# Hyena long convolution and neighborhood attention step with gating and layer norm

A Trainium2 kernel in Tile, and a series of changes to it. Each change is traced through the code, then its result is given.

Weight tiles come in by DMA as `raw` tiles (two slots) and are split into a rounded high part and a low remainder under the tags `wh` (two slots) and `wl` (three slots), which the tensor engine multiplies in three passes. `hand_over` projects the first values, queries and keys and starts the first gates, while the last long convolution and `attention_setup` are woven in beside it. The remaining query, key, gate and mixing weights form 21 pairs: `pair_tile` replaces each pair by seven half-size products, with `high` and `low` preparing the weights four products ahead and `spare` holding intermediate halves. Under `tc.manual_schedule` the loop over the eight entries of `HEADS`, called heads below, interleaves `mains(j)`, which makes these products, with `attend(j)`, which computes scores, softmax and values. Waits between engines and the handing on of slots follow from each tile's accesses.

## The kernel

This version passes the check below. Parts that the changes do not touch are left out, as marked.

~~~python
import math
from contextlib import ExitStack
import numpy as np
import concourse.bass as bass
import concourse.tile as tile
from concourse import mybir
from concourse._compat import with_exitstack
F32 = mybir.dt.float32
F32R = mybir.dt.float32r
AF = mybir.ActivationFunctionType
ALU = mybir.AluOpType
PSUM = bass.MemoryType.PSUM
D = 1024
LP = 128
LS = 512
NK = 8
NT = 640
HALF = 320
PC = 0
SC = 128
B7, B01 = slice(128, 192), slice(192, 320)
GAP = SC + 1
NG = LP + 1 + LS
ALPHA = 2.0 ** 0.25
LN_EPS = 1e-5
DECAY0 = float(np.float32(1.0) + np.float32(0.05))
BIG = 1e30
T_Q, T_K, T_V, T_GA, T_MH, T_MA, T_BH, T_BA, T_WO = 32, 40, 48, 56, 64, 72, 80, 88, 96
PACKS = (
# ... lines 30 to 33 left out
KP = slice(768, 896)
KWIN = ((0, 320), (64, 448), (320, 704), (448, 768))
TWIN = ((0, 320), (320, 704), (320, 704), (704, 1024))
@with_exitstack
def tile_hyena_natten_step(ctx: ExitStack, tc: tile.TileContext, a, o):
    nc = tc.nc
    P = 128
    def f(ap):
        return ap.bitcast(F32)
# ... lines 43 to 47 left out
    last = []
    def load_to(dst, src):
        ins = nc.sync.dma_start(dst, src)
        last[:] = [ins]
        if pinned[0]:
            tc.keep_in_program_order(ins)
    def weave(main, side, n_main, n_side):
        done, taken = 0, 0
        for _ in main:
            done += 1
            while taken * n_main < done * n_side:
                if next(side, StopIteration) is StopIteration:
                    break
                taken += 1
        for _ in side:
            pass
# ... lines 64 to 70 left out
    const = left.enter_context(tc.tile_pool(name="const", bufs=1))
    wp = left.enter_context(tc.tile_pool(name="wp", bufs=2))
    yhp = left.enter_context(tc.tile_pool(name="yhp", bufs=1))
    hp = right.enter_context(tc.tile_pool(name="hp", bufs=1, side="right"))
    ps_mm = ctx.enter_context(tc.tile_pool(name="ps_mm", bufs=4, space=PSUM))
    ps_ax = ctx.enter_context(tc.tile_pool(name="ps_ax", bufs=4, space=PSUM))
    def aux(name):
        return ps_ax.tile([P, 512], F32, tag="aux", name=name)
    def acc(name):
        return ps_mm.tile([P, 512], F32, tag="mm", name=name)
    def split(dst_h, dst_l, src, eng=None):
        hi = nc.scalar.activation(dst_h, src, AF.Copy)
        return hi, (eng or nc.vector).tensor_tensor(dst_l, src, f(dst_h), op=ALU.subtract)
    def row(pool, tag, name, dt=F32, bufs=NK + 1, n=NT):
        return pool.tile([P, NT + 4 if tag == "yh" else NT], dt, tag=tag, bufs=bufs, name=name)[:, :n]
    out = {"x0": {}}
    dram = ctx.enter_context(tc.tile_pool(name="dram", bufs=1, space=bass.MemoryType.DRAM))
    yh_d, ya_d, mh_d, ma_d, yu_d = (dram.tile([NK, P, NT], F32, tag=t, name=t) for t in ("yh_d", "ya_d", "mh_d", "ma_d", "yu_d"))
    v_d = dram.tile([4, P, 1280], F32, tag="v_d", name="v_d")
    tok_d = dram.tile([16, P, NT], F32, tag="tok_d", name="tok_d")
    def load_pack(i):
        pack = const.tile([P, sum(n for _, n in PACKS[i])], F32, tag=f"pack{i}", name=f"pack{i}")
        load_to(pack[:], a[f"pack{i}"])
        c0 = 0
        for name, n in PACKS[i]:
            out[name] = pack[:, c0 : c0 + n]
            c0 += n
    load_pack(0)
    cc, sel = out["cc"], out["sel"]
    bss = const.tile([P, 2, NK], F32, tag="bss", name="bss")
    class Rows:
        def __init__(self, tag, name):
            self.most = hp.tile([P, NK - 2, NT], F32R, tag=tag, name=name)
            self.pair = hp.tile([P, 2, NT], F32R, tag=tag + "p", name=name + "p")
        def __getitem__(self, at_):
            every, k, *rest = at_
            k0 = k.start if isinstance(k, slice) else k
            t, d = (self.most, 0) if k0 < 2 else (self.pair, 2) if k0 < 4 else (self.most, 2)
            return t[(every, slice(k.start - d, k.stop - d) if isinstance(k, slice) else k - d, *rest)]
    hH, hL = Rows("hH", "hH"), Rows("hL", "hL")
    st = const.tile([P, NK, 32], F32, tag="st", name="st")
    early, raws, banks = {}, {}, {}
    def wraw(i):
        raws[i] = wp.tile([P, 1024], F32, tag="raw", name=f"raw{i}")
        load_to(raws[i][:], a["wall"][i])
    def wtile(i, eng=None, dst=None, width=P):
        if i in early:
            return early.pop(i)
        if i not in raws:
            wraw(i)
        if dst is None:
            wh = wp.tile([P, 1024], F32R, tag="wh", name=f"wh{i}")
            wl = wp.tile([P, 1024], F32R, tag="wl", bufs=3, name=f"wl{i}")
            dst = [wh[:]], [wl[:]]
        raw, n = raws.pop(i), 1024 // len(dst[0])
        if eng == "dma":
            (wh,), (wl,) = dst
            nc.scalar.activation(wl, raw[:], AF.Copy, scale=-1.0)
            nc.gpsimd.dma_start(wl, a["wall"][i], accum_op=ALU.add)
            nc.scalar.activation(wh, raw[:], AF.Copy)
        else:
            for j, (wh, wl) in enumerate(zip(*dst)):
                split(wh, wl, raw[:, n * j : n * j + n], eng)
        return [[w[c // n][:, c % n : c % n + width] for c in range(0, 1024, width)] for w in dst]
    def mm3(out, lh, ll, rh, rl, start=True, stop=True):
        nc.tensor.matmul(out, lh, rh, start=start, stop=False, skip_group_check=True)
        nc.tensor.matmul(out, lh, rl, start=False, stop=False, skip_group_check=True)
        nc.tensor.matmul(out, ll, rh, start=False, stop=stop, skip_group_check=True)
# ... lines 139 to 160 left out
    hyc = hy.enter_context(tc.tile_pool(name="hyc", bufs=1, side="right"))
    hid = hyc.tile([P, 640], F32R, tag="hid", name="hid")
    hw = hy.enter_context(tc.tile_pool(name="hw", bufs=1, side="right"))
    hwa_stack = ctx.enter_context(ExitStack())
    hwa = hwa_stack.enter_context(tc.tile_pool(name="hwa", bufs=1))
    def temp(tag, name, bufs=1):
        return hw.tile([P, NT], F32, tag=tag, bufs=bufs, name=name)
# ... lines 168 to 170 left out
    MAGIC = 12582912.0
# ... lines 172 to 199 left out
    nc.gpsimd.memset(st[:], 0.0)
    def ada(ch, ps, raw):
        load_to(raw, a["wada"][ch])
        for t in range(2):
# ... lines 204 to 209 left out
    def prologue():
# ... lines 211 to 230 left out
        th0 = const.tile([P, 2 * NK], F32, tag="th0", name="th0")
        spare = const.tile([P, 1], F32, tag="spare", name="spare")
# ... lines 233 to 240 left out
        for k in range(NK):
            psa = aux(f"adaT{k}")
            wt = hw.tile([P, 2048], F32, tag="XWFXWFXW"[k], name=f"ada{k}")
# ... lines 244 to 246 left out
            row_ = hwa.tile([P, 2 * P], F32, tag="fb", bufs=2, name=f"row{k}")
# ... lines 248 to 267 left out
            mod = const.tile([P, 2, 2], F32, tag="mod", bufs=4, name=f"mod{k}")
# ... lines 269 to 272 left out
            hx = hwa.tile([P, NT], F32, tag="cv", bufs=2, name=f"hx{k}")
# ... lines 274 to 284 left out
            elif k == 7:
                w9 = hw.tile([P, 2, 1024], F32R, tag="X", name="w9")
                early[9] = wtile(9, dst=([w9[:, 0]], [w9[:, 1]]))
                load_filter(0)
                out["dft"] = hw.tile([P, 2560], F32, tag="F", name="draw")
# ... lines 290 to 294 left out
    dftH = hyc.tile([P, 2, 5, 2, P], F32R, tag="dftH", name="dftH")
    dftL = hyc.tile([P, 2, 5, 2, P], F32R, tag="dftL", name="dftL")
    ndH = hyc.tile([P, 2, P], F32R, tag="ndH", name="ndH")
    ndL = hyc.tile([P, 2, P], F32R, tag="ndL", name="ndL")
# ... lines 299 to 310 left out
    def load_decay(q, cls):
        pre[q, cls] = hwa.tile([P, 256], F32, tag="dec", bufs=2, name=f"dec{q}_{cls}")
        load_to(pre[q, cls][:], a["decay"][:, q, cls])
    def load_filter(q):
        pre[q] = hwa.tile([P, 512], F32, tag="sd", bufs=2, name=f"w3_{q}")
# ... lines 316 to 318 left out
    def filter_spectrum(q):
# ... lines 320 to 322 left out
        w3h = hwa.tile([P, 512], F32R, tag="w3h", name=f"w3h_{q}")
        w3l = hwa.tile([P, 512], F32R, tag="w3l", name=f"w3l_{q}")
        w3s = hwa.tile([P, 2, 256], F32, tag="fb", bufs=2, name=f"w3s_{q}")
# ... lines 326 to 334 left out
        hyd = out[f"hyd{q}"] = const.tile([P, 2], F32, tag="hyd", bufs=2, name=f"hyd{q}")
        nc.vector.scalar_tensor_tensor(hyd[:], pb0[:, :2], -DECAY0, out["hyd"][:, 2 * q : 2 * q + 2], op0=ALU.mult, op1=ALU.add)
        def src(cls):
# ... lines 338 to 344 left out
            sd = hwa.tile([P, 2, 256], F32, tag="fb", bufs=2, name=f"sd{q}_{cls}")
            nc.vector.tensor_tensor(sd[:], two(ps[:]), dec[:].unsqueeze(1).to_broadcast([P, 2, 256]), op=ALU.mult)
            sh = hw.tile([P, 2, 256], F32R, tag="shl", bufs=4, name=f"sh{q}_{cls}")
            sl = hw.tile([P, 2, 256], F32R, tag="shl", bufs=4, name=f"sl{q}_{cls}")
# ... lines 349 to 352 left out
        x = hw.tile([P, 10, 256], F32, tag="F", name=f"F{q}")
# ... lines 354 to 391 left out
    N_FILTER = 11
    zss = []
    for i in range(2):
        zs = hwa.tile([P, 644], F32, tag=f"zs{i}", name=f"zs{i}")
# ... lines 396 to 422 left out
    CS = (slice(0, HALF), slice(HALF, NT))
    def gate(th, p, one=1.0):
        nc.vector.scalar_tensor_tensor(th, th, one, p[:, :HALF], op0=ALU.add, op1=ALU.mult)
    def gate_tile(i, dst, eng=None):
# ... lines 427 to 430 left out
    def quarter_head(q):
        us = []
        out[f"u{q}"] = us
        for i in range(2):
            n = 2 * q + i
            u = hw.tile([P, NG + 1], F32, tag="u", bufs=4, name=f"u{n}")
            x1 = hwa.tile([P, NG + 1], F32, tag="cv", bufs=2, name=f"x1_{n}")
# ... lines 438 to 450 left out
    def quarter_tail(q):
        for i in range(2):
            n = 2 * q + i
            out["x0"][n] = row(yhp, "yh", f"x0_{n}", n=NG + 1)
            yield from conv_tile(16 + n, out["x0"][n])
            gate_conv(n)
            yield
    def long_conv(q):
        us, F, ident = out[f"u{q}"], out[f"F{q}"], out["ident"]
        def src(cls):
            ps = aux(f"ut{q}_{cls}")
            for i in range(2):
                s = us[i][:, GAP + cls : NG : 4] if cls < 4 else us[i][:, :LP]
                nc.tensor.transpose(ps[:, i * P : i * P + P], s, ident)
            uh = hw.tile([P, 256], F32R, tag="uhl", bufs=4, name=f"uh{q}_{cls}")
            ul = hw.tile([P, 256], F32R, tag="uhl", bufs=4, name=f"ul{q}_{cls}")
            split(uh[:], ul[:], ps[:, :256])
            return (uh[:], ul[:]), (uh[:], ul[:])
        X = hw.tile([P, 10, 256], F32, tag="X", name=f"X{q}")
        e = hw.tile([P, 4, 256], F32, tag="e", name=f"e_X{q}")
        plus = hw.tile([P, 4, 256], F32, tag="plus", name=f"pl_X{q}")
        minus = hw.tile([P, 4, 256], F32, tag="minus", name=f"mi_X{q}")
        for g in range(2):
            srcs = [src(2 * g), src(2 * g + 1)]
            yield
            pc = aux(f"c{g}_X{q}")
            psn = aux(f"s{g}_X{q}")
            for i in range(2):
                dft_pair((pc[:, 256 * i : 256 * i + 256], psn[:, 256 * i : 256 * i + 256]), 2 * g + i, *srcs[i])
            if g == 0:
                nc.scalar.activation(e[:, 0:2], two(pc[:]), AF.Copy)
                nc.scalar.activation(e[:, 2:4], two(psn[:]), AF.Copy)
            else:
                nc.vector.tensor_tensor(plus[:, 0:2], e[:, 0:2], two(pc[:]), op=ALU.add)
                nc.vector.tensor_tensor(minus[:, 0:4:3], e[:, 0:2], two(pc[:]), op=ALU.subtract)
                nc.vector.tensor_tensor(plus[:, 2:4], e[:, 2:4], two(psn[:]), op=ALU.add)
                nc.vector.tensor_tensor(minus[:, 1:3], e[:, 2:4], two(psn[:]), op=ALU.subtract)
            yield
        s4 = src(4)
        pp = aux(f"p_X{q}")
        dft_pair((pp[:, 0:256], pp[:, 256:512]), 4, *s4)
        nc.scalar.activation(X[:, 4:10:5], two(pp[:]), AF.Copy)
        nc.vector.tensor_tensor(X[:, 0:6:5], plus[:, 0:4:2], plus[:, 1:4:2], op=ALU.add)
        nc.vector.tensor_tensor(X[:, 1:7:5], plus[:, 0:4:2], plus[:, 1:4:2], op=ALU.subtract)
        yield
        nc.vector.tensor_tensor(X[:, 2:9:6], minus[:, 0:2], minus[:, 2:4], op=ALU.add)
        nc.vector.tensor_tensor(X[:, 3:8:4], minus[:, 0:2], minus[:, 2:4], op=ALU.subtract)
        yield
        W = hw.tile([P, 10, 256], F32, tag="W", name=f"W{q}")
        nc.vector.tensor_tensor(W[:, 0:5], X[:, 0:5], F[:, 5:10], op=ALU.mult)
        nc.vector.tensor_tensor(W[:, 5:10], X[:, 5:10], F[:, 0:5], op=ALU.mult)
        yield
        nc.vector.tensor_tensor(X[:], X[:], F[:], op=ALU.mult)
        yield
        R = out[f"R{q}"] = X
        out[f"W{q}"] = W
        nc.vector.tensor_tensor(R[:, 0:5], X[:, 0:5], X[:, 5:10], op=ALU.subtract)
        nc.vector.tensor_tensor(R[:, 5:10], W[:, 0:5], W[:, 5:10], op=ALU.add)
        yield
    def long_conv_back(q):
        us, ident, hyd, R, W = out[f"u{q}"], out["ident"], out[f"hyd{q}"], out[f"R{q}"], out[f"W{q}"]
        ab = hw.tile([P, 4, 256], F32, tag="plus", name=f"ab{q}")
        gd = hw.tile([P, 4, 256], F32, tag="minus", name=f"gd{q}")
        nc.vector.tensor_tensor(ab[:, 0:2], R[:, 0:6:5], R[:, 1:7:5], op=ALU.add)
        nc.vector.tensor_tensor(gd[:, 0:2], R[:, 2:8:5], R[:, 3:9:5], op=ALU.add)
        yield
        pq = W
        nc.vector.tensor_tensor(pq[:, 0:6:5], ab[:, 0:2], gd[:, 0:2], op=ALU.add)
        nc.vector.tensor_tensor(pq[:, 2:8:5], ab[:, 0:2], gd[:, 0:2], op=ALU.subtract)
        yield
        nc.vector.tensor_tensor(ab[:, 2:4], R[:, 0:6:5], R[:, 1:7:5], op=ALU.subtract)
        nc.vector.tensor_tensor(gd[:, 2], R[:, 7], R[:, 8], op=ALU.subtract)
        nc.vector.tensor_tensor(gd[:, 3], R[:, 2], R[:, 3], op=ALU.subtract)
        yield
        nc.vector.tensor_tensor(pq[:, 3:7:3], ab[:, 2:4], gd[:, 2:4], op=ALU.add)
        nc.vector.tensor_tensor(pq[:, 1:9:7], ab[:, 2:4], gd[:, 2:4], op=ALU.subtract)
        yield
        ye = hw.tile([P, 4, 256], F32, tag="e", name=f"ye{q}")
        yp = hw.tile([P, 256], F32, tag="minus", name=f"yep{q}")
        for g, rs_ in enumerate(((0, 2), (1, 3), (4,))):
            pb = aux(f"yb{q}_{g}")
            dst = ye[:, 2 * g : 2 * g + 2] if g < 2 else yp[:]
            for i, r in enumerate(rs_):
                s = pq[:, r : r + 6 : 5] if r < 4 else R[:, 4:10:5]
                ph = hw.tile([P, 2, 256], F32R, tag="shl", bufs=4, name=f"ph{q}_{r}")
                pl = hw.tile([P, 2, 256], F32R, tag="shl", bufs=4, name=f"pl{q}_{r}")
                split(ph[:], pl[:], s)
                for c in range(2):
                    mm3(
                        pb[:, i * 256 : i * 256 + 256], dftH[:, 1, r, c, :], dftL[:, 1, r, c, :],
                        ph[:, c], pl[:, c], start=(c == 0), stop=(c == 1),
                    )
            nc.scalar.activation(dst, two(pb[:]) if g < 2 else pb[:, :256], AF.Copy)
            yield
        outp = aux(f"yp{q}")
        for i in range(2):
            nc.tensor.transpose(outp[:, i * P : i * P + P], yp[:, i * P : i * P + P], ident)
        for i in range(2):
            up = us[i][:, :LP]
            nc.vector.scalar_tensor_tensor(
                up, up, hyd[:, i : i + 1], outp[:, i * P : i * P + P], op0=ALU.mult, op1=ALU.add
            )
        for i in range(2):
            n = 2 * q + i
            oy = aux(f"y{n}")
            for j, r in enumerate((0, 2, 1, 3)):
                nc.tensor.transpose(oy[:, r * P : r * P + P], ye[:, j, i * P : i * P + P], ident)
            uv = us[i][:, GAP:NG].rearrange("p (m r) -> p r m", r=4)
            nc.vector.scalar_tensor_tensor(
                uv, uv, hyd[:, i : i + 1], oy[:].rearrange("p (r m) -> p r m", r=4), op0=ALU.mult, op1=ALU.add
            )
            gate_conv(n)
            yield
    def values(m, home=None):
        w = [wtile(T_V + 2 * m + i, "dma", width=256) for i in range(2)]
        ps = [acc(f"v{m}_{i}") for i in range(2)]
        def passes(k):
            wh, wl = w[k // 4][0][k % 4], w[k // 4][1][k % 4]
            return ((hH, wh, k == 0, False), (hL, wh, False, False), (hH, wl, False, k == NK - 1))
        for half in range(2):
            ks = range(4 * half, 4 * half + 4)
            for k in ks:
                for x, wk, first, last in passes(k):
                    for t in range(4):
                        nc.tensor.matmul(
                            ps[t // 2][:, t % 2 * 256 : t % 2 * 256 + 256], x[:, k, P * t : P * t + P], wk,
                            start=first and t % 2 == 0, stop=last, skip_group_check=True,
                        )
                yield
            if half:
                parts = [ps[0][:], ps[1][:]]
            else:
                pe = acc(f"ve{m}")
            for k in ks:
                for x, wk, first, last in passes(k):
                    nc.tensor.matmul(pe[:, :256], x[:, k, P * 4 :], wk, start=first, stop=last, skip_group_check=True)
            yield
        if home is None:
            v = out[f"v{m}"] = slot(m, "v", f"v{m}")
            for c, p in ((0, parts[0]), (512, parts[1]), (1024, pe[:, :256])):
                nc.scalar.activation(v[:, c : c + p.shape[-1]], p, AF.Copy)
        else:
            for i, p in enumerate(parts):
                v = hwa.tile([P, NG + 1], F32, tag="cv", bufs=2, name=f"v{m}_{i}")
                nc.scalar.activation(v[:, :512], p, AF.Copy)
                nc.scalar.activation(v[:, 512:640], pe[:, 128 * i : 128 * i + 128], AF.Copy)
                nc.sync.dma_start(home[m][:, 512 * i : 512 * i + 512], v[:, :512])
                nc.sync.dma_start(home[m][:, 1024 + 128 * i : 1152 + 128 * i], v[:, 512:640])
                if i == 0:
                    nc.sync.dma_start(o["new_v"][:, m * 256 : m * 256 + 256], v[:, :256])
            yield
            return
        nc.sync.dma_start(o["new_v"][:, m * 256 : m * 256 + 256], v[:, :256])
        yield
    def reload_values(m):
        out[f"v{m}"] = slot(m, "v", f"v{m}")
        load_to(out[f"v{m}"][:], v_d[m])
    N_VALUES = 11
    N_CONV, N_BACK = 10, 9
    SUMS = ("t2", "t3", "t1", "t4")
# ... lines 611 to 643 left out
    def braid(x, y):
        gens = [x, y]
        while gens:
            for g in list(gens):
                if next(g, StopIteration) is StopIteration:
                    gens.remove(g)
                else:
                    yield
    def chain(*gens):
        for g in gens:
            yield from g
# ... lines 655 to 662 left out
    sums = chain(token_sums(0), token_sums(1))
    def along(main, side, every):
        for i, _ in enumerate(main):
            if i % every == 0:
# ... lines 667 to 676 left out
    PS_ = slice(PC, PC + LP)
    SLOT = dict(q=NT, ql=NT, k=896, kl=896, v=5 * 256)
    def slot(j, tag, name, dt=F32):
        pool = out["slots_l" if j % 2 == 0 else "slots_q" if tag[0] == "q" else "slots_r"]
        return pool.tile([P, SLOT[tag]], dt, tag=tag, name=name)
    def whole(t):
        return t
# ... lines 684 to 687 left out
    def q_half(j, hf, src, then=at_once):
# ... lines 689 to 700 left out
        then(lows)
    def queries(j):
        for hf, p in enumerate((yield from proj(T_Q + j, eng="dma"))):
            q_half(j, hf, p[:, :HALF])
        yield
    def cached_keys(j):
        raw = out[f"ck{j}"] = const.tile([P, 196], F32, tag="pack1", name=f"ck{j}")[:, :P]
        load_to(raw, a["ck"][j])
    def k_half(j, hf, src, sign=1.0, then=at_once):
# ... lines 710 to 712 left out
        parts = (
            ((slice(128, 192), whole, src[:, :64]), (slice(320, 832), heads_of, two(src[:, 64:HALF]))) if hf else
            ((slice(704, 768), whole, src[:, B7]), (slice(0, 128), whole, src[:, B01]), (KP, whole, src[:, PS_]))
        )
        for cs, shape, x in parts:
            nc.scalar.activation(shape(k[:, cs]), x, AF.Copy, scale=sign)
        if not hf:
            kp = const.tile([P, P], F32, tag="kp", name=f"kp{j}")[:]
            nc.scalar.activation(kp, src[:, PS_], AF.Copy, scale=sign)
            nc.sync.dma_start(o["new_kT"][j], kp)
            raw = out[f"ck{j}"]
            nc.scalar.activation(heads_of(k[:, 192:704]), raw.unsqueeze(1).to_broadcast([P, 2, P]), AF.Copy)
        def lows():
            for cs, shape, x in parts:
                nc.vector.scalar_tensor_tensor(shape(kl[:, cs]), x, sign, f(shape(k[:, cs])), op0=ALU.mult, op1=ALU.subtract)
            if not hf:
                for cs in (slice(192, 320), slice(448, 576)):
                    nc.vector.tensor_tensor(kl[:, cs], raw, f(k[:, cs]), op=ALU.subtract)
        then(lows)
    def keys(j):
        cached_keys(j)
        for hf, p in enumerate((yield from proj(T_K + j, eng="dma"))):
            k_half(j, hf, p[:, :HALF])
        yield
    def hand_over():
        yield from quarter_tail(3)
        hwa_stack.close()
        out["slots_l"] = left.enter_context(tc.tile_pool(name="slots_l", bufs=1))
        out["slots_q"] = left.enter_context(tc.tile_pool(name="slots_q", bufs=1))
        yield from chain(values(0), queries(0), keys(0))
        out["slots_r"] = left.enter_context(tc.tile_pool(name="slots_r", bufs=1))
        yield from chain(queries(1), keys(1))
        reload_values(1)
        wraw(T_GA)
        wraw(T_GA + 1)
        load_pair(0)
        yield from gate_a(0)
        load_pair(1)
        for g in range(AHEAD - 1):
            if g == 1:
                sum1(0)
            high(g)
            low(g)
        yield from gate_a(1)
        scratch()
    tail = ctx.enter_context(ExitStack())
    ac = ctx.enter_context(ExitStack())
    edges, biases = {}, {}
    def attention_setup():
        nonlocal at, sp, tp
        hy.close()
        sp = ac.enter_context(tc.tile_pool(name="sp", bufs=1, side="right"))
        tp = left.enter_context(tc.tile_pool(name="tp", bufs=1))
        homes = iter([(tp, "tr", 4)] * 4 + [(sp, "tr", 3)] * 3 + [(yhp, "yh", NK + 1)])
        at = ac.enter_context(tc.tile_pool(name="at", bufs=1, side="right"))
        for name in SUMS:
            if name == "t1":
                biases[0] = [bias_tile(h) for h in range(2)]
            for r in range(2):
                for i in range(2):
                    pool, tag, bufs = (yhp, "yh", NK + 1) if r == 0 else next(homes)
                    t = row(pool, tag, f"{name}_{r}{i}", F32R, bufs)
                    tok[name][i].append(t)
                    load_to(f(t), tok_d[4 * SUMS.index(name) + 2 * r + i])
        spare.append(sp.tile([P, HALF], F32, tag="yu", name="yu")[:])
        for b, c in ((0, 0), (3, 320)):
            for h in range(2):
                edges[b, h] = at.tile([P, 384], F32, tag=f"edge{b}{h}", name=f"edge{b}{h}")
                nc.gpsimd.memset(edges[b, h][:, c : c + 64], 0.0)
        yield
    at = sp = tp = None
    queue, time = [], [0]
    spare = []
    def scratch():
        for t in (hH, hL):
            for k in range(2):
                load_to(f(t[:, k, HALF:]), f(t[:, 2 + k, :HALF]))
        for tag in ("hHp", "hLp"):
            t = hp.tile([P, 2, NT], F32, tag=tag, name=f"spare_{tag}")
            spare.extend(t[:, k, c] for k in range(2) for c in CS)
    def later(fn, n=1):
        queue.append((time[0] + n, fn))
    def tick():
        time[0] += 1
        due = [fn for t, fn in queue if t <= time[0]]
        queue[:] = [x for x in queue if x[0] > time[0]]
        for fn in due:
            fn()
    def drain():
        while queue:
            tick()
    tok = {t: [[], []] for t in SUMS}
    def bias_tile(hd):
        tm = at.tile([P, 1024], F32, tag="tm", bufs=4, name=f"tm{hd}")
        load_to(tm[:], a["bias"][hd])
        return tm
    def score(dst, j, qs, ks):
        q, ql, k, kl = (out[f"{t}{j}"] for t in ("q", "ql", "k", "kl"))
        for i, (x, y) in enumerate(((q, k), (ql, k), (q, kl))):
            for h in range(2):
                nc.tensor.matmul(dst[h], x[rows(h), qs], y[rows(h), ks], start=i == 0, stop=i == 2, skip_group_check=True)
    def scores(j, b, s):
        lo, hi = KWIN[b]
        score([t[:, : hi - lo] for t in s], j, blk(2 * b, 2), slice(lo, hi))
    LIVE = (slice(64, 384), slice(0, 384), slice(0, 384), slice(0, 320))
    def probs(ns, ss):
        sm = at.tile([P, 3, 6], F32, tag="sm", bufs=3, name=f"sm{ns[0]}")
        todo = []
        for i, n in enumerate(ns):
            j, b = divmod(n, 4)
            lo, hi = TWIN[b]
            ps = [
                edges[b, h] if b in (0, 3) else at.tile([P, 384], F32, tag="p", bufs=4, name=f"p{j}_{h}_{b}") for h in range(2)
# ... lines 826 to 829 left out
        pp = at.tile([P, 2, P], F32, tag="pp", bufs=2, name=f"pp{j}") if b == 0 else None
        head[j].setdefault("pp", pp)
        def reduced(part):
            def run():
                for pv, s_, t_, c in part:
                    nc.vector.tensor_tensor_reduce(
                        pv, s_, t_, -1.0, 3.0e38, ALU.add, ALU.min, accum_out=sm[:, 0, c : c + 1]
                    )
            return run
        def powers(part):
            def run():
                for pv, _, _, c in part:
                    nc.scalar.activation(
                        pv, pv, AF.Exp, scale=-1.0, bias=sm[:, 0, c : c + 1], accum_out=sm[:, 1, c : c + 1]
                    )
            return run
        def prompt(stage):
            def run():
                for h in range(2):
                    s_, c = ss[ns[0]][h][:, 384:512], 4 + h
                    if stage == 0:
                        nc.vector.tensor_reduce(sm[:, 0, c : c + 1], s_, axis=mybir.AxisListType.X, op=ALU.max, negate=True)
                    else:
                        nc.scalar.activation(
                            pp[:, h], s_, AF.Exp, scale=1.0, bias=sm[:, 0, c : c + 1], accum_out=sm[:, 1, c : c + 1]
                        )
            return run
# ... lines 857 to 871 left out
    CHUNKS = (
# ... lines 873 to 877 left out
    def transposed(j, b, ps, pp, delay):
# ... lines 879 to 881 left out
        for h in range(2):
# ... lines 883 to 887 left out
            ptS = at.tile([P, 512], F32, tag="pts", bufs=4, name=f"pts{j}_{h}_{b}")
# ... lines 889 to 894 left out
    def block_scores(n, s):
        j, b = divmod(n, 4)
        if b == 0:
            cv = at.tile([P, P], F32, tag="cacheV", bufs=2, name=f"cv{j}")
# ... lines 899 to 905 left out
    def gated(j, o_, *spans):
        def run():
            yo = tp.tile([P, P], F32, tag="yo", bufs=3, name=f"yo{j}")
            c0 = 0
            for cols in spans:
                n = cols.stop - cols.start
                nc.vector.tensor_tensor(yo[:, c0 : c0 + n], out[f"sg{j}"][:, cols], o_[:, c0 : c0 + n], op=ALU.mult)
                (nc.scalar if j == 7 else nc.sync).dma_start(ya_d[j][:, cols], yo[:, c0 : c0 + n])
                c0 += n
# ... lines 915 to 926 left out
    def tiled(i):
# ... lines 928 to 941 left out
        if ns:
            probs(ns, ss)
            if ns[0] % 4 == 0 and ns[0] // 4 + 1 < NK:
                biases[ns[0] // 4 + 1] = [bias_tile(2 * (ns[0] // 4) + 2 + h) for h in range(2)]
    def turned(i):
        for n in (2 * i - 2, 2 * i - 1):
            j, b = divmod(n, 4)
            st_ = head[j]
            st_["t", b] = transposed(j, b, st_[b], st_["pp"] if b == 2 else None, 1 + n % 2)
    def attend(j):
        for i in range(2 * j, 2 * j + 2 if j < 7 else 2 * j + 4):
            tiled(i)
            yield
            if 0 < i < 17:
                turned(i)
                yield
    N_ATT = 4
    def gate_a(j):
        out[f"sg{j}"] = sg = at.tile([P, NT], F32, tag="sg", bufs=2, name=f"sg{j}")
        yield from gate_tile(T_GA + j, sg[:], "dma")
        yield
    def operand(name):
        if name in tok:
            return lambda i, k: tok[name][i][k // 2][:, HALF * (k % 2) : HALF * (k % 2) + HALF]
        i0, j = int(name[1]) - 1, int(name[2]) - 1
        if name == "b11":
            return lambda i, k: (hH, hL)[i][:, k % 2, CS[k // 2]]
        return lambda i, k: (hH, hL)[i][:, 4 * i0 + k, CS[j]]
    ORDER = ("b11", "t2", "t3", "t1", "b21", "t4", "b22")
    RING = ("wl", "wl", "wh", "wl", "wh")
    SIGN = (1.0, -1.0)
    AHEAD = 4
    made, sums_, rings = {}, {}, {}
    def load_pair(p):
        if p >= len(pairs):
            return
        i0, i1 = pairs[p]
        wall = a["wall"]
        ra = wp.tile([P, 1024], F32, tag="raw", name=f"ra{p}")
        rb = sp.tile([P, 1024], F32, tag="rb", bufs=2, name=f"rb{p}")
        s2 = sp.tile([P, 512], F32, tag="s", bufs=3, name=f"s2_{p}")[:]
        load_to(ra[:], wall[i0])
        load_to(rb[:], wall[i1])
        load_to(s2, wall[i0][:, :512])
        a11, a12, s3, a22 = (r[:, 512 * h : 512 * h + 512] for r in (ra, rb) for h in range(2))
        nc.gpsimd.dma_start(s2, wall[i1][:, :512], accum_op=ALU.add)
        nc.gpsimd.dma_start(s3, wall[i1][:, 512:], accum_op=ALU.add)
        sums_[p] = [a11, None, s2, s3, a12, a22, None]
    def sum1(p):
        s_ = sums_[p]
        s_[1] = s_[6] = sp.tile([P, 512], F32, tag="s", bufs=3, name=f"s1_{p}")[:]
        nc.vector.tensor_tensor(s_[1], s_[2], s_[5], op=ALU.add)
# ... lines 994 to 996 left out
    def high(g):
        if g < 7 * len(pairs):
            tag = RING[g % 5]
            made[g] = wp.tile([P, 2, 512], F32R, tag=tag, bufs=2 if tag == "wh" else 3, name=f"wb{g}")
            nc.scalar.activation(made[g][:, 0], sums_[g // 7][g % 7], AF.Copy)
    def low(g):
        if g < 7 * len(pairs):
            nc.vector.tensor_tensor(made[g][:, 1], sums_[g // 7][g % 7], f(made[g][:, 0]), op=ALU.subtract)
    def ring(name, *ids):
        n = rings[name] = rings.get(name, -1) + 1
        return spare[ids[n % len(ids)]]
    def new_c():
        return ring("c", 1, 2, 3, 4)
    def pair_tile(p, use):
        ps = {}
        def post(j, dst):
            if j == 0:
                ps["u"] = ring("u", 0)
                nc.scalar.activation(ps["u"], dst, AF.Copy)
            elif j == 1:
                nc.vector.tensor_tensor(ps["u"], ps["u"], dst, op=ALU.subtract)
            elif j == 4:
                use(0, 0, dst)
            else:
                c = ps["c"] = ps["c"] if j == 3 else new_c()
                nc.vector.tensor_tensor(c, dst, c if j == 3 else ps["u"], op=ALU.add)
                if j != 2:
                    later(lambda: use(*{3: (1, 1), 5: (1, 0), 6: (0, 1)}[j], c))
        for j in range(7):
            g = 7 * p + j
            if j < 4:
                ps["xyvz"[j]] = acc(f"sp{p}_{j}")[:, :HALF]
            dst, x = ps["xyvzxvz"[j]], operand(ORDER[j])
            for k in range(4):
                wh, wl = (made[g][:, i, P * k : P * k + P] for i in range(2))
                for i, (wk, xi) in enumerate(((wh, 0), (wh, 1), (wl, 0))):
                    nc.tensor.matmul(
                        dst, wk, x(xi, k), start=j < 4 and k == 0 and i == 0, stop=k == 3 and i == 2, skip_group_check=True,
                    )
                if k == 1:
                    tick()
                    t = g + AHEAD + 1
                    if t < 7 * len(pairs) and t % 7 in (1, 6):
                        (sum1 if t % 7 == 1 else sum6)(t // 7)
                    for t in (g + AHEAD - 1, g + AHEAD) if g == 0 else (g + AHEAD,):
                        high(t)
                        if t < AHEAD:
                            low(t)
                    yield
            tick()
            low(g + AHEAD)
            later(lambda j=j, dst=dst: post(j, dst))
            if j == 3:
                load_pair(p + 2)
            yield
    def queries_keys(p, j):
        cached_keys(j)
        return pair_tile(p, lambda i, hf, src: k_half(j, hf, src, -1.0, later) if i else q_half(j, hf, src, later))
    def gates_a(p, j):
        def use(i, hf, src):
            if f"sg{j + i}" not in out:
                out[f"sg{j + i}"] = at.tile([P, NT], F32, tag="sg", bufs=2, name=f"sg{j + i}")
            sg = out[f"sg{j + i}"][:, CS[hf]]
            nc.scalar.activation(sg, src, AF.Tanh, scale=0.5)
            later(lambda: gate(sg, src, SIGN[i]))
        return pair_tile(p, use)
    def mix(p, m):
        dst, n0 = mh_d if m < 4 else ma_d, 2 * (m % 4)
        def use(i, hf, src):
            th = new_c() if hf == i == 0 else src
            nc.scalar.activation(th, src, AF.Tanh, scale=0.5 * SIGN[i])
            nc.scalar.dma_start(dst[n0 + i][:, CS[hf]], th)
        return pair_tile(p, use)
    def gates_h(p, m):
        yu = {}
        def fetch(i, hf):
            yu[i, hf] = ring("yu", 6, 7, 8)
            load_to(yu[i, hf], yu_d[2 * m + i][:, CS[hf]])
        def use(i, hf, src):
            th, y = spare[5], new_c() if hf == i == 0 else src
            nc.scalar.activation(th, src, AF.Tanh, scale=0.5)
            def rest():
                nc.vector.scalar_tensor_tensor(y, th, SIGN[i], src, op0=ALU.add, op1=ALU.mult)
                nc.vector.tensor_tensor(y, y, yu[i, hf], op=ALU.mult)
                nc.gpsimd.dma_start(yh_d[2 * m + i][:, CS[hf]], y)
                if (i, hf) == (1, 1):
                    fetch(0, 1)
            later(rest)
        for i, hf in ((1, 1), (0, 0), (1, 0)):
            fetch(i, hf)
        return pair_tile(p, use)
    N_PAIR = 14
    HEADS = ("h0 m0", "q2 h1 m1", "q3 m2 a2", "q4 h2 m3", "q5 m4 a4", "q6 h3 m5", "q7 a6", "m6 m7")
    MAKE = dict(a=gates_a, h=gates_h, q=queries_keys, m=mix)
    def tiles_of(item):
        n = int(item[1:])
        return {
            "a": (T_GA + n, T_GA + n + 1), "h": (24 + 2 * n, 25 + 2 * n), "q": (T_Q + n, T_K + n),
            "m": ((T_MH if n < 4 else T_MA) + 2 * (n % 4), (T_MH if n < 4 else T_MA) + 2 * (n % 4) + 1),
        }[item[0]]
    items = [item for h in HEADS for item in h.split()]
    pairs = [tiles_of(item) for item in items]
    weave(hand_over(), chain(long_conv(3), long_conv_back(3), attention_setup()), 4 * NK + N_VALUES, N_CONV + N_BACK + 1)
    def yh_home(i):
        if i < 4:
            return slot(0, ("q", "ql", "k", "kl")[i], f"yhs{i}", F32R)[:, :NT]
        return row(yhp, "yh", f"yhs{i}", F32R)[:] if i < 13 else row(tp, "tr", f"yhs{i}", F32R, 4)[:]
    yhH, yhL, yraw = [], [], {}
    def yh_raw(n):
        if n not in (4, 5):
            if n % 2 == 0:
                out["stage"] = slot(0, "v", f"yhraw{n}")
            yraw[n] = out["stage"][:, NT * (n % 2) : NT * (n % 2) + NT]
        else:
            yraw[n] = slot(1, ("q", "ql")[n % 2], f"yhraw{n}")[:]
        load_to(yraw[n], yh_d[n])
    def yh_split(n):
        yhH.append(yh_home(2 * n))
        yhL.append(yh_home(2 * n + 1))
        split(yhH[n], yhL[n], yraw[n])
    def mains(j):
        if j in (3, 5):
            reload_values((j + 1) // 2)
        p = sum(len(h.split()) for h in HEADS[:j])
        for item in HEADS[j].split():
            yield from MAKE[item[0]](p, int(item[1:]))
            p += 1
    with tc.manual_schedule(engines={mybir.EngineType.PE, mybir.EngineType.DVE, mybir.EngineType.Activation}):
        for j in range(8):
            side, n_main, n_side = attend(j), N_PAIR * len(HEADS[j].split()), N_ATT if j < 7 else N_ATT + 3
            done = taken = 0
            for _ in mains(j):
                done += 1
                while taken * n_main < done * n_side:
                    if next(side, StopIteration) is StopIteration:
                        break
                    taken += 1
# ... lines 1134 to 1136 left out
    ac.close()
    pinned[0] = True
    for n in range(2):
        yh_raw(n)
        yh_split(n)
    wraw(T_BH)
    yh_raw(2)
    yh_raw(3)
    wraw(T_BH + 1)
    for n in range(4, 6):
        yh_raw(n)
    for n in range(2, NK):
        yh_split(n)
        if n in (3, 4):
            yh_raw(n + 3)
    mp = tail.enter_context(tc.tile_pool(name="mp", bufs=1, side="right"))
    lp = left.enter_context(tc.tile_pool(name="lp", bufs=1))
    yaHs, yaLs = (Rows(t, f"ya_{t}") for t in ("hH", "hL"))
    yaH, yaL = ([t[:, n] for n in range(NK)] for t in (yaHs, yaLs))
    gbc = lp.tile([P, 2, D], F32, tag="gbc", name="gbc")
    def gate_rows():
        for k in range(NK):
            raw = slot(k % 2, "v", f"gate{k}")[:, :D]
            load_to(raw, a["wgate"][k])
            yield
            for c in range(2):
                s_ = st[:, k, c : c + 1]
                if k == 0:
                    ins = nc.vector.tensor_scalar_mul(gbc[:, c], raw, s_)
                else:
                    ins = nc.vector.scalar_tensor_tensor(gbc[:, c], raw, s_, gbc[:, c], op0=ALU.mult, op1=ALU.add)
                if c == 0:
                    tc.keep_in_program_order(ins)
    wo = {}
    def wo_row(t, i, n):
        return lp.tile([P, D], F32R, tag=f"{t}{i}", name=f"{t}{i}_{n}")[:]
    def out_weight(k):
        raw = wp.tile([P, D], F32, tag="raw", name=f"wo{k}")
        load_to(raw[:], a["wall"][T_WO + k])
        if k < 4:
            wh, wl = (wo_row(t, k, T_WO + k) for t in ("woh", "wol"))
        else:
            if k < 6:
                wh = slot(k - 4, "v", f"woh{k}", F32R)[:, :D]
            else:
                wh = wp.tile([P, D], F32R, tag="wh", name=f"woh{k}")[:]
            if k == 5:
                wl = wp.tile([P, D], F32R, tag="raw", name="wol5")[:]
            else:
                wl = wp.tile([P, D], F32R, tag="wl", bufs=3, name=f"wol{k}")[:]
# ... lines 1187 to 1206 left out
    eps = lp.tile([P, 1], F32, tag="eps", name="eps")
    nc.gpsimd.memset(eps[:], LN_EPS)
    def gate_bias():
        quarter = lp.tile([P, 1], F32R, tag="quarter", name="quarter")
        nc.scalar.activation(quarter[:], eps[:], AF.Copy, scale=0.0, bias=0.25)
        b0 = wp.tile([P, D], F32, tag="raw", name="b0")
        load_to(b0[:], a["rows"][0:1].to_broadcast([P, D]))
        for c in range(2):
            for c0, n in ((0, 384), (384, 384), (768, 256)):
                cs = slice(c0, c0 + n)
                gt = out["slots_r"].tile([P, 2, 384], F32R, tag="kl" if (c0 // 384 + c) % 2 else "k", name="gt")
# ... lines 1218 to 1240 left out
    fin = ctx.enter_context(tc.tile_pool(name="fin", bufs=1, side="right"))
    bc = fin.tile([P, 2, D], F32, tag="bc", name="bc")
# ... lines 1243 to 1261 left out
    def norm_tile(t, ps, last):
        x = fin.tile([P, D], F32, tag="x", bufs=2, name=f"x{t}")
        load_to(x[:], a["xB"][t])
        r = fin.tile([P, D], F32, tag="r", bufs=2, name=f"r{t}")
        st6 = fin.tile([P, 3, 6], F32, tag="st6", bufs=2, name=f"st6_{t}")
# ... lines 1267 to 1272 left out
        mv = fin.tile([P, 5], F32, tag="mv", bufs=2, name=f"mv{t}")
# ... lines 1274 to 1338 left out
def _to_blocks(t):
    return np.roll(t.reshape(8, 8, 8, 1024).transpose(1, 0, 2, 3), 1, axis=0).reshape(512, 1024)
def _from_blocks(t):
    return np.roll(t.reshape(8, 8, 8, 1024), -1, axis=0).transpose(1, 0, 2, 3).reshape(1, 512, 1024)
# ... lines 1343 to 1397 left out
_OUTS = dict(y=(5, 128, 1024), new_kT=(8, 128, 128), new_v=(128, 1024))
def kernel(**inputs):
# ... lines 1400 to 1403 left out
    a = {n: nc.dram_tensor(n, v.shape, mybir.dt.from_np(v.dtype), kind="ExternalInput").ap() for n, v in arrays.items()}
    o = {n: nc.dram_tensor(n, s, F32, kind="ExternalOutput").ap() for n, s in _OUTS.items()}
# ... lines 1406 to 1415 left out
~~~

## The check

Each version is built for the chip and then run in the instruction-level simulator with its race detector on. The run must end, and the outputs must be finite and agree with the reference within bounds. A version can fail by a data race (a PSUM bank conflict among them), a semaphore race, a deadlock, NaN or inf, wrong values, a read of memory that it has not written, or a refusal by the build. The simulator fills memory that was never written with NaN and refuses most reads of bytes that still belong to an earlier tile. Tile gives a tile its slot at its first write; tiles of one tag take their slots in the order in which the code first writes them, while other ready work may be reordered; a deadlock over slots is found when the kernel is built.

## Change 1, to the kernel above

~~~diff
--- before.py
+++ after.py
@@ -748,7 +748,7 @@
         load_pair(0)
         yield from gate_a(0)
         load_pair(1)
-        for g in range(AHEAD - 1):
+        for g in range(AHEAD):
             if g == 1:
                 sum1(0)
             high(g)
~~~

The loop in `hand_over` that builds weight tiles ahead of the first pair runs `high(g)` and `low(g)` for one more `g`, that is `AHEAD` times. Two things are to be checked: whether `gate_a(1)` can get its `wl` slot after `made[3]` has taken one, and whether the `made[3]` that `pair_tile` reads is complete, given that `pair_tile` also makes it at `g == 0`.

Tag `wl` has 3 slots. Its first writes now come as `wl56` for `gate_a(0)`, `made[0]`, `made[1]`, `made[3]`, then `wl57` for `gate_a(1)`; `RING` gives `made[2]` the tag `wh`. `made[3]` takes the slot that `wl56` leaves after the first gate's matmuls. Only `high(3)` and `low(3)` touch this tile, because `pair_tile` replaces the entry at `g == 0` and reads `made[3]` only when `g` is 3. Its slot is free once `low(3)` ends, so `wl57` gets it without any work of the first pair.

In `pair_tile` at `g == 0`, the tuple `(g + AHEAD - 1, g + AHEAD)` gives t = 3 and 4. `high(3)` allocates a fresh tile, and `if t < AHEAD:` runs `low(3)`, so both planes are written before product 3. The fresh tile's slot comes from `wl57`, whose readers are the second gate's matmuls, earlier in the code. Its source `s3` is the first half of `rb0`, complete before either making. The tile read at product 3 is whole.

Verdict: it passes the check.

Result: the version passed the check.

## Change 2, on top of change 1

~~~diff
--- before.py
+++ after.py
@@ -98,16 +98,8 @@
     load_pack(0)
     cc, sel = out["cc"], out["sel"]
     bss = const.tile([P, 2, NK], F32, tag="bss", name="bss")
-    class Rows:
-        def __init__(self, tag, name):
-            self.most = hp.tile([P, NK - 2, NT], F32R, tag=tag, name=name)
-            self.pair = hp.tile([P, 2, NT], F32R, tag=tag + "p", name=name + "p")
-        def __getitem__(self, at_):
-            every, k, *rest = at_
-            k0 = k.start if isinstance(k, slice) else k
-            t, d = (self.most, 0) if k0 < 2 else (self.pair, 2) if k0 < 4 else (self.most, 2)
-            return t[(every, slice(k.start - d, k.stop - d) if isinstance(k, slice) else k - d, *rest)]
-    hH, hL = Rows("hH", "hH"), Rows("hL", "hL")
+    hH = hp.tile([P, NK, NT], F32R, tag="hH", name="hH")
+    hL = hp.tile([P, NK, NT], F32R, tag="hL", name="hL")
     st = const.tile([P, NK, 32], F32, tag="st", name="st")
     early, raws, banks = {}, {}, {}
     def wraw(i):
@@ -743,8 +735,6 @@
         out["slots_r"] = left.enter_context(tc.tile_pool(name="slots_r", bufs=1))
         yield from chain(queries(1), keys(1))
         reload_values(1)
-        wraw(T_GA)
-        wraw(T_GA + 1)
         load_pair(0)
         yield from gate_a(0)
         load_pair(1)
@@ -754,7 +744,6 @@
             high(g)
             low(g)
         yield from gate_a(1)
-        scratch()
     tail = ctx.enter_context(ExitStack())
     ac = ctx.enter_context(ExitStack())
     edges, biases = {}, {}
@@ -774,7 +763,7 @@
                     t = row(pool, tag, f"{name}_{r}{i}", F32R, bufs)
                     tok[name][i].append(t)
                     load_to(f(t), tok_d[4 * SUMS.index(name) + 2 * r + i])
-        spare.append(sp.tile([P, HALF], F32, tag="yu", name="yu")[:])
+        spare.extend(sp.tile([P, HALF], F32, tag=f"yu{i}", name=f"yu{i}")[:] for i in range(2))
         for b, c in ((0, 0), (3, 320)):
             for h in range(2):
                 edges[b, h] = at.tile([P, 384], F32, tag=f"edge{b}{h}", name=f"edge{b}{h}")
@@ -782,14 +771,7 @@
         yield
     at = sp = tp = None
     queue, time = [], [0]
-    spare = []
-    def scratch():
-        for t in (hH, hL):
-            for k in range(2):
-                load_to(f(t[:, k, HALF:]), f(t[:, 2 + k, :HALF]))
-        for tag in ("hHp", "hLp"):
-            t = hp.tile([P, 2, NT], F32, tag=tag, name=f"spare_{tag}")
-            spare.extend(t[:, k, c] for k in range(2) for c in CS)
+    spare = [f(t[:, k, HALF:]) for t in (hH, hL) for k in range(4)]
     def later(fn, n=1):
         queue.append((time[0] + n, fn))
     def tick():
@@ -822,12 +804,12 @@
             j, b = divmod(n, 4)
             lo, hi = TWIN[b]
             ps = [
-                edges[b, h] if b in (0, 3) else at.tile([P, 384], F32, tag="p", bufs=4, name=f"p{j}_{h}_{b}") for h in range(2)
+                edges[b, h] if b in (0, 3) else at.tile([P, 384], F32, tag="p", bufs=5, name=f"p{j}_{h}_{b}") for h in range(2)
             ]
             head[j][b] = ps
             todo += [(ps[h][:, LIVE[b]], ss[n][h][:, : hi - lo], head[j]["tm"][h][:, lo:hi], 2 * i + h) for h in range(2)]
         j, b = divmod(ns[0], 4)
-        pp = at.tile([P, 2, P], F32, tag="pp", bufs=2, name=f"pp{j}") if b == 0 else None
+        pp = at.tile([P, 2, P], F32, tag="p", bufs=5, name=f"pp{j}") if b == 0 else None
         head[j].setdefault("pp", pp)
         def reduced(part):
             def run():
@@ -964,11 +946,9 @@
         if name in tok:
             return lambda i, k: tok[name][i][k // 2][:, HALF * (k % 2) : HALF * (k % 2) + HALF]
         i0, j = int(name[1]) - 1, int(name[2]) - 1
-        if name == "b11":
-            return lambda i, k: (hH, hL)[i][:, k % 2, CS[k // 2]]
         return lambda i, k: (hH, hL)[i][:, 4 * i0 + k, CS[j]]
     ORDER = ("b11", "t2", "t3", "t1", "b21", "t4", "b22")
-    RING = ("wl", "wl", "wh", "wl", "wh")
+    RING = ("wh", "wl", "wl", "wh", "wl")
     SIGN = (1.0, -1.0)
     AHEAD = 4
     made, sums_, rings = {}, {}, {}
@@ -1038,10 +1018,7 @@
                     t = g + AHEAD + 1
                     if t < 7 * len(pairs) and t % 7 in (1, 6):
                         (sum1 if t % 7 == 1 else sum6)(t // 7)
-                    for t in (g + AHEAD - 1, g + AHEAD) if g == 0 else (g + AHEAD,):
-                        high(t)
-                        if t < AHEAD:
-                            low(t)
+                    high(g + AHEAD)
                     yield
             tick()
             low(g + AHEAD)
@@ -1070,15 +1047,15 @@
     def gates_h(p, m):
         yu = {}
         def fetch(i, hf):
-            yu[i, hf] = ring("yu", 6, 7, 8)
+            yu[i, hf] = ring("yu", 7, 8, 9)
             load_to(yu[i, hf], yu_d[2 * m + i][:, CS[hf]])
         def use(i, hf, src):
-            th, y = spare[5], new_c() if hf == i == 0 else src
+            th = ring("th", 5, 6)
             nc.scalar.activation(th, src, AF.Tanh, scale=0.5)
             def rest():
-                nc.vector.scalar_tensor_tensor(y, th, SIGN[i], src, op0=ALU.add, op1=ALU.mult)
-                nc.vector.tensor_tensor(y, y, yu[i, hf], op=ALU.mult)
-                nc.gpsimd.dma_start(yh_d[2 * m + i][:, CS[hf]], y)
+                gate(th, src, SIGN[i])
+                nc.vector.tensor_tensor(th, th, yu[i, hf], op=ALU.mult)
+                nc.gpsimd.dma_start(yh_d[2 * m + i][:, CS[hf]], th)
                 if (i, hf) == (1, 1):
                     fetch(0, 1)
             later(rest)
@@ -1151,7 +1128,7 @@
             yh_raw(n + 3)
     mp = tail.enter_context(tc.tile_pool(name="mp", bufs=1, side="right"))
     lp = left.enter_context(tc.tile_pool(name="lp", bufs=1))
-    yaHs, yaLs = (Rows(t, f"ya_{t}") for t in ("hH", "hL"))
+    yaHs, yaLs = (hp.tile([P, NK, NT], F32R, tag=t, name=f"ya_{t}") for t in ("hH", "hL"))
     yaH, yaL = ([t[:, n] for n in range(NK)] for t in (yaHs, yaLs))
     gbc = lp.tile([P, 2, D], F32, tag="gbc", name="gbc")
     def gate_rows():
~~~

The change makes `hH` and `hL` single tiles, builds `spare` from their halves, drops `scratch` and the early `wraw` calls, reorders `RING`, and puts `pp` under tag `p`. Two things are to be checked: whether `gate_a(1)` gets its `raw`, `wh` and `wl` slots without waiting on later work, and whether no read needs the old contents of the `spare` halves once `ring` hands them out.

Tag `raw` has 2 slots. Without the early `wraw` calls its first writes come as `ra0` in `load_pair(0)`, `raw56` in `wtile` for `gate_a(0)`, `ra1` in `load_pair(1)`, and `raw57` for `gate_a(1)`. `ra1` takes the slot that `raw56` leaves, so `raw57` finds `ra0` and `ra1`. The second half of `ra0` is `sums_[0][4]`, read by `high(4)`, which only `pair_tile` calls. `ra1` is first read by `high(7)`, later still. `RING[4]` is now `"wl"`, so `made[4]` is first written after `wl57`, and `wl57` is copied from `raw57`. The circle closes: `raw57` waits for `ra0`, `ra0` for `high(4)`, `high(4)` for `wl57`, `wl57` for `raw57`.

The new `RING` adds a second wait: `made[0]` and `made[3]` fill both `wh` slots ahead of `wh57`. It is met later, since `wh57` is also copied from `raw57`.

Eight `spare` entries are second halves of rows 0 to 3. `ORDER` reads `b11`, `b21` and `b22`, never that block, so this place holds; the build deadlocks over `raw`.

Verdict: it deadlocks.

Result: the version deadlocked.

~~~text
DeadlockException: Deadlock detected!
Tile v2_6082 (needed by I-6083, InstDMACopy from kernel.py::50) is waiting for a slot of tag 'v' of pool 'slots_l' (bufs=1); all of that tag's slots are held by v0_3889.
Tile rb2_4610 (needed by I-4613, InstDMACopy from kernel.py::50) is waiting for a slot of tag 'rb' of pool 'sp' (bufs=2); all of that tag's slots are held by rb0_4330, rb1_4400.
Tile tm4_4921 (needed by I-4922, InstDMACopy from kernel.py::50) is waiting for a slot of tag 'tm' of pool 'at' (bufs=4); all of that tag's slots are held by tm0_4108, tm1_4110, tm2_4525, tm3_4527.
Tile ck3_5481 (needed by I-5482, InstDMACopy from kernel.py::50) is waiting for a slot of tag 'pack1' of pool 'const' (bufs=1); all of that tag's slots are held by ck2_4869.
[cut]
~~~

## Change 3, to the kernel above

~~~diff
--- before.py
+++ after.py
@@ -1115,7 +1115,7 @@
         yhL.append(yh_home(2 * n + 1))
         split(yhH[n], yhL[n], yraw[n])
     def mains(j):
-        if j in (3, 5):
+        if j in (1, 3, 5):
             reload_values((j + 1) // 2)
         p = sum(len(h.split()) for h in HEADS[:j])
         for item in HEADS[j].split():
~~~

The change makes `mains(1)` call `reload_values(1)`, in addition to the call in `hand_over`. Two things are to be checked: whether the `v` slot of `slots_r` can pass to the second `v1` tile without waiting on a read that comes after it, and whether every attention read of `out["v1"]` finds a tile that has been loaded from `v_d[1]`.

`slot(1, "v", ...)` lies in `slots_r`, where tag `v` has 1 slot. `values(m)` uses weight tiles `T_V + 2 * m + i` for two values of i, against one tile `T_Q + j` per head, so `v1` serves heads 2 and 3. The second load is issued in the first step of `mains(1)`, before any step of `attend(1)`. Until then only `attend(0)` has run, and `turned(1)` there takes n = 0 and 1, which `divmod(n, 4)` puts in head 0. The first `v1` tile is therefore touched only by its own load, and its slot passes on when that load ends.

`reload_values(1)` rebinds `out["v1"]` to the new tile and then loads it from `v_d[1]`. Heads 2 and 3 look the name up afterwards, so they get the second tile and wait for its load. Between `hand_over` and `mains(1)` the printed code calls no `values`, so `v_d[1]` is unchanged and both loads bring the same bytes. No wait points forward, and no read sees an unloaded tile.

Verdict: it passes the check.

Result: the version passed the check.

## Change 4, to the kernel above

This one passes the check and is taken as given; a later change starts from it.

~~~diff
--- before.py
+++ after.py
@@ -758,6 +758,14 @@
     tail = ctx.enter_context(ExitStack())
     ac = ctx.enter_context(ExitStack())
     edges, biases = {}, {}
+    homes = []
+    def load_sums(r, names):
+        for name in names:
+            for i in range(2):
+                pool, tag, bufs = homes.pop(0) if r else (yhp, "yh", NK + 1)
+                t = row(pool, tag, f"{name}_{r}{i}", F32R, bufs)
+                tok[name][i].append(t)
+                load_to(f(t), tok_d[4 * SUMS.index(name) + 2 * r + i])
     def attention_setup():
         nonlocal at, sp, tp
         hy.close()
~~~

## Change 5, on top of change 4

~~~diff
--- before.py
+++ after.py
@@ -737,24 +737,25 @@
     def hand_over():
         yield from quarter_tail(3)
         hwa_stack.close()
+        load_sums(0, SUMS[:3])
         out["slots_l"] = left.enter_context(tc.tile_pool(name="slots_l", bufs=1))
         out["slots_q"] = left.enter_context(tc.tile_pool(name="slots_q", bufs=1))
         yield from chain(values(0), queries(0), keys(0))
         out["slots_r"] = left.enter_context(tc.tile_pool(name="slots_r", bufs=1))
-        yield from chain(queries(1), keys(1))
-        reload_values(1)
+        yield from queries(1)
         wraw(T_GA)
         wraw(T_GA + 1)
-        load_pair(0)
+        yield from keys(1)
+        early[T_GA] = wtile(T_GA, "dma")
+    def first_gates():
+        early[T_GA + 1] = wtile(T_GA + 1)
         yield from gate_a(0)
-        load_pair(1)
         for g in range(AHEAD - 1):
             if g == 1:
                 sum1(0)
             high(g)
             low(g)
         yield from gate_a(1)
-        scratch()
     tail = ctx.enter_context(ExitStack())
     ac = ctx.enter_context(ExitStack())
     edges, biases = {}, {}
@@ -771,17 +772,8 @@
         hy.close()
         sp = ac.enter_context(tc.tile_pool(name="sp", bufs=1, side="right"))
         tp = left.enter_context(tc.tile_pool(name="tp", bufs=1))
-        homes = iter([(tp, "tr", 4)] * 4 + [(sp, "tr", 3)] * 3 + [(yhp, "yh", NK + 1)])
+        homes[:] = [(sp, "tr", 3)] * 3 + [(tp, "tr", 4)] * 4 + [(yhp, "yh", NK + 1)]
         at = ac.enter_context(tc.tile_pool(name="at", bufs=1, side="right"))
-        for name in SUMS:
-            if name == "t1":
-                biases[0] = [bias_tile(h) for h in range(2)]
-            for r in range(2):
-                for i in range(2):
-                    pool, tag, bufs = (yhp, "yh", NK + 1) if r == 0 else next(homes)
-                    t = row(pool, tag, f"{name}_{r}{i}", F32R, bufs)
-                    tok[name][i].append(t)
-                    load_to(f(t), tok_d[4 * SUMS.index(name) + 2 * r + i])
         spare.append(sp.tile([P, HALF], F32, tag="yu", name="yu")[:])
         for b, c in ((0, 0), (3, 320)):
             for h in range(2):
@@ -980,15 +972,19 @@
     SIGN = (1.0, -1.0)
     AHEAD = 4
     made, sums_, rings = {}, {}, {}
+    def load_a(p):
+        raws["a", p] = wp.tile([P, 1024], F32, tag="raw", name=f"ra{p}")
+        load_to(raws["a", p][:], a["wall"][pairs[p][0]])
     def load_pair(p):
-        if p >= len(pairs):
-            return
+        if p < len(pairs):
+            load_a(p)
+            load_b(p)
+    def load_b(p):
         i0, i1 = pairs[p]
         wall = a["wall"]
-        ra = wp.tile([P, 1024], F32, tag="raw", name=f"ra{p}")
+        ra = raws.pop(("a", p))
         rb = sp.tile([P, 1024], F32, tag="rb", bufs=2, name=f"rb{p}")
         s2 = sp.tile([P, 512], F32, tag="s", bufs=3, name=f"s2_{p}")[:]
-        load_to(ra[:], wall[i0])
         load_to(rb[:], wall[i1])
         load_to(s2, wall[i0][:, :512])
         a11, a12, s3, a22 = (r[:, 512 * h : 512 * h + 512] for r in (ra, rb) for h in range(2))
@@ -1105,6 +1101,17 @@
     items = [item for h in HEADS for item in h.split()]
     pairs = [tiles_of(item) for item in items]
     weave(hand_over(), chain(long_conv(3), long_conv_back(3), attention_setup()), 4 * NK + N_VALUES, N_CONV + N_BACK + 1)
+    raws["a", 0] = slot(1, "v", "ra0")
+    load_to(raws["a", 0][:, :1024], a["wall"][pairs[0][0]])
+    load_b(0)
+    load_sums(1, SUMS[:2])
+    biases[0] = [bias_tile(h) for h in range(2)]
+    load_sums(1, SUMS[2:3])
+    load_sums(0, SUMS[3:])
+    load_sums(1, SUMS[3:])
+    pinned[0] = True
+    load_pair(1)
+    pinned[0] = False
     def yh_home(i):
         if i < 4:
             return slot(0, ("q", "ql", "k", "kl")[i], f"yhs{i}", F32R)[:, :NT]
@@ -1123,13 +1130,16 @@
         yhL.append(yh_home(2 * n + 1))
         split(yhH[n], yhL[n], yraw[n])
     def mains(j):
-        if j in (3, 5):
+        if j in (1, 3, 5):
             reload_values((j + 1) // 2)
         p = sum(len(h.split()) for h in HEADS[:j])
         for item in HEADS[j].split():
             yield from MAKE[item[0]](p, int(item[1:]))
             p += 1
     with tc.manual_schedule(engines={mybir.EngineType.PE, mybir.EngineType.DVE, mybir.EngineType.Activation}):
+        for _ in first_gates():
+            pass
+        scratch()
         for j in range(8):
             side, n_main, n_side = attend(j), N_PAIR * len(HEADS[j].split()), N_ATT if j < 7 else N_ATT + 3
             done = taken = 0
~~~

The change spreads the token-sum loads, puts `ra0` in a `v` slot, issues both gate `wraw` calls before `keys(1)`, and moves the first gates into the manual schedule. Two things are to be checked: whether `keys(1)` can get a `raw` slot before the gate weights in `raw` are consumed, and whether `ra0` is fully read before `reload_values(1)` needs its slot.

Tag `raw` has 2 slots. After `queries(1)` the code calls `wraw(T_GA)` and `wraw(T_GA + 1)`, so `raw56` and `raw57` take both. Only then does `keys(1)` start. Its weight is `T_K + 1` = 41, found in neither `early` nor `raws`, so `wtile` calls `wraw(41)` and `raw41` stands third in the tag's order.

`raw56` is read by `early[T_GA] = wtile(T_GA, "dma")`, which stands after `yield from keys(1)`; `raw57` is read later still, in `first_gates`. Both readers write `wl` and `wh` tiles, and those of weight 41 come first in the code. So `raw41` waits for the slot of `raw56`, `raw56` for its copy into `wl56`, `wl56` for the first write of `wl41`, and `wl41` is copied from `raw41`. `raw57` gives no way out, since `wh57` stands behind `wh41`.

`ra0` is read for pair 0, in `first_gates` and in `mains(0)`, ahead of `reload_values(1)` in `mains(1)`. That order is right, but it lies behind the keys, and the build deadlocks.

Verdict: it deadlocks.

Result: the version deadlocked.

~~~text
DeadlockException: Deadlock detected!
Tile spare_hLp_4485 (needed by I-4487, InstDMACopy from kernel.py::50) is waiting for a slot of tag 'hLp' of pool 'hp' (bufs=1); all of that tag's slots are held by hLp_88.
Tile v2_6088 (needed by I-6089, InstDMACopy from kernel.py::50) is waiting for a slot of tag 'v' of pool 'slots_l' (bufs=1); all of that tag's slots are held by v0_3903.
Tile raw41_4233 (needed by I-4234, InstDMACopy from kernel.py::50) is waiting for a slot of tag 'raw' of pool 'wp' (bufs=2); all of that tag's slots are held by raw56_4227, raw57_4229.
Tile v1_4873 (needed by I-4874, InstDMACopy from kernel.py::50) is waiting for a slot of tag 'v' of pool 'slots_r' (bufs=1); all of that tag's slots are held by ra0_4313.
[cut]
~~~

## Change 6, to the kernel above

This one passes the check and is taken as given; a later change starts from it.

~~~diff
--- before.py
+++ after.py
@@ -972,15 +972,19 @@
     SIGN = (1.0, -1.0)
     AHEAD = 4
     made, sums_, rings = {}, {}, {}
+    def load_a(p):
+        raws["a", p] = wp.tile([P, 1024], F32, tag="raw", name=f"ra{p}")
+        load_to(raws["a", p][:], a["wall"][pairs[p][0]])
     def load_pair(p):
-        if p >= len(pairs):
-            return
+        if p < len(pairs):
+            load_a(p)
+            load_b(p)
+    def load_b(p):
         i0, i1 = pairs[p]
         wall = a["wall"]
-        ra = wp.tile([P, 1024], F32, tag="raw", name=f"ra{p}")
+        ra = raws.pop(("a", p))
         rb = sp.tile([P, 1024], F32, tag="rb", bufs=2, name=f"rb{p}")
         s2 = sp.tile([P, 512], F32, tag="s", bufs=3, name=f"s2_{p}")[:]
-        load_to(ra[:], wall[i0])
         load_to(rb[:], wall[i1])
         load_to(s2, wall[i0][:, :512])
         a11, a12, s3, a22 = (r[:, 512 * h : 512 * h + 512] for r in (ra, rb) for h in range(2))
~~~

## Change 7, on top of change 6

This one passes the check and is taken as given; later changes start from it.

~~~diff
--- before.py
+++ after.py
@@ -737,17 +737,21 @@
     def hand_over():
         yield from quarter_tail(3)
         hwa_stack.close()
+        load_sums(0, SUMS[:3])
         out["slots_l"] = left.enter_context(tc.tile_pool(name="slots_l", bufs=1))
         out["slots_q"] = left.enter_context(tc.tile_pool(name="slots_q", bufs=1))
         yield from chain(values(0), queries(0), keys(0))
         out["slots_r"] = left.enter_context(tc.tile_pool(name="slots_r", bufs=1))
-        yield from chain(queries(1), keys(1))
-        reload_values(1)
+        yield from queries(1)
+        last_keys = keys(1)
+        yield next(last_keys)
         wraw(T_GA)
         wraw(T_GA + 1)
-        load_pair(0)
+        yield from last_keys
+        early[T_GA] = wtile(T_GA, "dma")
+    def first_gates():
+        early[T_GA + 1] = wtile(T_GA + 1)
         yield from gate_a(0)
-        load_pair(1)
         for g in range(AHEAD - 1):
             if g == 1:
                 sum1(0)
@@ -758,22 +762,21 @@
     tail = ctx.enter_context(ExitStack())
     ac = ctx.enter_context(ExitStack())
     edges, biases = {}, {}
+    homes = []
+    def load_sums(r, names):
+        for name in names:
+            for i in range(2):
+                pool, tag, bufs = homes.pop(0) if r else (yhp, "yh", NK + 1)
+                t = row(pool, tag, f"{name}_{r}{i}", F32R, bufs)
+                tok[name][i].append(t)
+                load_to(f(t), tok_d[4 * SUMS.index(name) + 2 * r + i])
     def attention_setup():
         nonlocal at, sp, tp
         hy.close()
         sp = ac.enter_context(tc.tile_pool(name="sp", bufs=1, side="right"))
         tp = left.enter_context(tc.tile_pool(name="tp", bufs=1))
-        homes = iter([(tp, "tr", 4)] * 4 + [(sp, "tr", 3)] * 3 + [(yhp, "yh", NK + 1)])
+        homes[:] = [(sp, "tr", 3)] * 3 + [(tp, "tr", 4)] * 4 + [(yhp, "yh", NK + 1)]
         at = ac.enter_context(tc.tile_pool(name="at", bufs=1, side="right"))
-        for name in SUMS:
-            if name == "t1":
-                biases[0] = [bias_tile(h) for h in range(2)]
-            for r in range(2):
-                for i in range(2):
-                    pool, tag, bufs = (yhp, "yh", NK + 1) if r == 0 else next(homes)
-                    t = row(pool, tag, f"{name}_{r}{i}", F32R, bufs)
-                    tok[name][i].append(t)
-                    load_to(f(t), tok_d[4 * SUMS.index(name) + 2 * r + i])
         spare.append(sp.tile([P, HALF], F32, tag="yu", name="yu")[:])
         for b, c in ((0, 0), (3, 320)):
             for h in range(2):
@@ -1101,6 +1104,17 @@
     items = [item for h in HEADS for item in h.split()]
     pairs = [tiles_of(item) for item in items]
     weave(hand_over(), chain(long_conv(3), long_conv_back(3), attention_setup()), 4 * NK + N_VALUES, N_CONV + N_BACK + 1)
+    raws["a", 0] = slot(1, "v", "ra0")
+    load_to(raws["a", 0][:, :1024], a["wall"][pairs[0][0]])
+    load_b(0)
+    load_sums(1, SUMS[:2])
+    biases[0] = [bias_tile(h) for h in range(2)]
+    load_sums(1, SUMS[2:3])
+    load_sums(0, SUMS[3:])
+    load_sums(1, SUMS[3:])
+    pinned[0] = True
+    load_pair(1)
+    pinned[0] = False
     def yh_home(i):
         if i < 4:
             return slot(0, ("q", "ql", "k", "kl")[i], f"yhs{i}", F32R)[:, :NT]
@@ -1119,13 +1133,16 @@
         yhL.append(yh_home(2 * n + 1))
         split(yhH[n], yhL[n], yraw[n])
     def mains(j):
-        if j in (3, 5):
+        if j in (1, 3, 5):
             reload_values((j + 1) // 2)
         p = sum(len(h.split()) for h in HEADS[:j])
         for item in HEADS[j].split():
             yield from MAKE[item[0]](p, int(item[1:]))
             p += 1
     with tc.manual_schedule(engines={mybir.EngineType.PE, mybir.EngineType.DVE, mybir.EngineType.Activation}):
+        for _ in first_gates():
+            pass
+        scratch()
         for j in range(8):
             side, n_main, n_side = attend(j), N_PAIR * len(HEADS[j].split()), N_ATT if j < 7 else N_ATT + 3
             done = taken = 0
~~~

## Change 8, on top of change 7

~~~diff
--- before.py
+++ after.py
@@ -758,7 +758,6 @@
             high(g)
             low(g)
         yield from gate_a(1)
-        scratch()
     tail = ctx.enter_context(ExitStack())
     ac = ctx.enter_context(ExitStack())
     edges, biases = {}, {}
@@ -1112,9 +1111,7 @@
     load_sums(1, SUMS[2:3])
     load_sums(0, SUMS[3:])
     load_sums(1, SUMS[3:])
-    pinned[0] = True
     load_pair(1)
-    pinned[0] = False
     def yh_home(i):
         if i < 4:
             return slot(0, ("q", "ql", "k", "kl")[i], f"yhs{i}", F32R)[:, :NT]
~~~

The change removes the `scratch()` call at the end of `first_gates`, leaving the one after it, and no longer pins the loads of `load_pair(1)` to program order. Two things are to be checked: whether the remaining `scratch()` supplies every `spare` entry and `b11` copy before use, and whether the DMAs of `load_pair(1)`, free to be reordered, get their slots without a cycle of waits.

The remaining `scratch()` stands after the `first_gates()` loop and before `for j in range(8):`. In `hH` and `hL` it copies the first halves of rows 2 and 3 into the second halves of rows 0 and 1, which `b11` reads through `k % 2` and `CS[k // 2]` at k = 2 and 3. It then adds 2 x 2 x 2 = 8 entries behind the `yu` tile that `attention_setup` appended, giving indices 0 to 8. The users take 0, 1 to 4, 5, and 6 to 8. The copies and the new tiles wait only for accesses to `hH` and `hL` earlier in the code, so every entry exists before the first pair.

`load_pair(1)` issues three loads and two accumulating DMAs. In the 2-slot `raw`, `ra1` follows `raw56` and `raw57`, and `raw56` is consumed by `early[T_GA] = wtile(T_GA, "dma")` inside `hand_over`. `rb1` is second of 2 slots. `s2_0`, `s2_1` and the later `s1_0` fill the 3 slots of `s`. Each accumulation follows its load because both write the same tile. No load waits on `first_gates`, so freedom to reorder closes no circle.

Verdict: it passes the check.

Result: the version passed the check.
